# A change to a kernel

A Trainium2 kernel in Tile. Each change is traced through the code before it is run; then its result is given, and at the end why.

## The inputs

From the reference program:

~~~python
D_MODEL = 1024
BATCH = 1
SEQ = 256
DEPTH = 2
HEAD_DIM = 64
D_MIX = D_MODEL
N_HEADS_A = 4
N_HEADS_B = 4
N_HEADS_C = D_MIX // HEAD_DIM - N_HEADS_A - N_HEADS_B
ROPE_DIM = HEAD_DIM // 4
ROPE_THETA = 500000.0
MOBA_BLOCK = 256
MOBA_TOPK = 3
DSA_TOPK = 256
IDX_HEADS = 8
IDX_DIM = 64
Q_BLOCK = 128
D_FF = 2816
N_MOD = 9
RMS_EPS = 1e-6
NEG = -1e30
SPLIT_SIZES = (N_HEADS_A * HEAD_DIM, N_HEADS_A * HEAD_DIM, N_HEADS_A * HEAD_DIM,
               N_HEADS_B * HEAD_DIM, N_HEADS_B * HEAD_DIM, N_HEADS_B * HEAD_DIM,
               IDX_HEADS * IDX_DIM, IDX_DIM, IDX_HEADS,
               N_HEADS_C * HEAD_DIM, N_HEADS_C * HEAD_DIM, N_HEADS_C * HEAD_DIM)
D_IN = sum(SPLIT_SIZES)
DEPTH_2 = 4
N_MIXERS = 3
N_A = (DEPTH_2 + 2) // 3
N_B = (DEPTH_2 + 1) // 3
N_C = DEPTH_2 // 3
EPS = 1e-6
CONV_W = 4
N_MEM = 256
M_D_INNER = 2 * D_MODEL
M_HEAD_DIM = 64
M_HEADS = M_D_INNER // M_HEAD_DIM
M_GROUPS = 8
M_STATE = 128
M_IN = M_D_INNER + M_CONV_DIM + M_HEADS
def setup_inputs(seed=0):
    out = dict(first_inputs(seed))
    for name, value in second_inputs(seed + 1).items():
        if name != "x":
            out[name + "_2"] = value
    return out
def setup_inputs(seed=0):
    import zlib
    import numpy as np
    out = dict(_drawn_inputs(seed))
    spreads = {}
    factors = {'qk_g': 8.0,
     'out_g': 3.321,
     'ln_xattn_2': 8.0,
     'ln_mem_2': 8.0,
     'ln_ffn_2': 2.743,
     'm_conv_b_2': 6.522,
     'm_d_2': 4.96,
     'm_norm_w_2': 3.453,
     'h_lower_bounds_2': 8.0,
     'h_norm_w_2': 7.475,
     'g_a_log_2': 2.693,
     'g_norm_w_2': 8.0,
     'f_conv_b_2': 8.0}
    for name, (base, spread) in spreads.items():
        noise = np.random.default_rng([zlib.crc32(name.encode()), seed]).standard_normal(out[name].shape)
        drawn = base * np.exp(spread * noise) if base else spread * noise
        out[name] = __import__('jax').numpy.asarray(drawn.astype(out[name].dtype))
    for name, factor in factors.items():
        out[name] = (out[name] * factor).astype(out[name].dtype)
    return out
~~~

## The kernel

This version passes the check below. Parts that the changes do not touch are left out, as marked.

~~~python
from contextlib import ExitStack, contextmanager
import numpy as np
import concourse.bass as bass
import concourse.tile as tile
from concourse import mybir
F32 = mybir.dt.float32
F32R = mybir.dt.float32r
BF16 = mybir.dt.bfloat16
AF = mybir.ActivationFunctionType
OP = mybir.AluOpType
AX = mybir.AxisListType
PSUM = bass.MemoryType.PSUM
P = 128
T = 256
D = 1024
KC = D // P
FF = 2816
DEPTH = 2
DEPTH2 = 4
EPS = 1e-6
BIG = -1e30
COLS = [
    ("ln_mem", 32), ("norm_g", 48), ("b_ada", 144), ("out_g", 16),
    ("ln_mix", 32), ("ln_xattn", 32), ("ln_ffn", 32), ("final", 8),
    ("m_conv_w", 256), ("m_conv_b", 64), ("m_dt_bias", 2), ("m_a_log", 2), ("m_d", 32),
    ("m_norm_w", 32), ("h_lb", 32), ("h_norm_w", 1), ("g_conv_w", 128), ("g_a_log", 1),
    ("g_dt_bias", 1), ("g_norm_w", 1), ("f_conv_w", 264), ("f_conv_b", 88),
]
NMEM = 32
COFF, NCOL = {}, 0
for _n, _w in COLS:
    COFF[_n] = NCOL
    NCOL += _w
CONSTS = ["ident", "upper", "lstrict", "ntri", "tri64", "ctri64", "block64", "supper"]
# ... lines 35 to 37 left out
    same = (r // 64) == (c // 64)
# ... lines 39 to 56 left out
def _prepare(i):
    i = {k: np.ascontiguousarray(np.asarray(v)) for k, v in i.items()}
    def cols(a):
        return a.reshape(-1, P).T
    def pad(a):
        out = np.zeros((a.shape[0], P), a.dtype)
        out[:, : a.shape[1]] = a
        return out.T
    def pad32(a):
        out = np.zeros((a.shape[0], P), a.dtype)
        out[:, 32 : 32 + a.shape[1]] = a
        return out.T
    def up(w, order=None):
        lead, n = w.shape[:-2], w.shape[-1]
        w = w.reshape(-1, KC, P, n // P, P)
        if order is not None:
            w = w[:, :, :, order]
        nb = w.shape[3]
        w = w.reshape(-1, KC, P, nb // 2, 2 * P).transpose(0, 3, 2, 1, 4)
        return np.ascontiguousarray(w).reshape(*lead, nb // 2, P, KC * 2 * P)
    def down(w):
        lead, k = w.shape[:-2], w.shape[-2]
        w = w.reshape(-1, k // 256, 2, P, D).transpose(0, 1, 3, 2, 4)
        return np.ascontiguousarray(w).reshape(*lead, k // 256, P, 2 * D)
    def wide(w):
        lead, n = w.shape[:-2], w.shape[-1]
        w = w.reshape(-1, 2, 4, P, n).transpose(0, 1, 3, 2, 4)
        return np.ascontiguousarray(w).reshape(*lead, 2, P, 4 * n)
    def flat(w):
        lead, n = w.shape[:-2], w.shape[-1]
        w = w.reshape(-1, KC, P, n).transpose(0, 2, 1, 3)
        return np.ascontiguousarray(w).reshape(*lead, P, KC * n)
# ... lines 89 to 122 left out
    order = [b for g in range(8) for b in (16 + 2 * g, 17 + 2 * g, 32 + g, 40 + g, 2 * g, 2 * g + 1)]
    o["min"] = up(w[..., : 48 * P], order)
    o["mdt"] = flat(pad128(w[..., 48 * P :]))
    o["mout"] = down(i["m_out_w_2"])
# ... lines 127 to 135 left out
    o["gab"] = flat(pad128(np.concatenate([w[..., 6144:6160], z16, w[..., 6160:6176]], axis=-1)))
    o["gout"] = down(i["g_out_w_2"])
    w = i["f_up_2"]
    o["fg"], o["fu"], o["fd"] = up(w[..., :FF]), up(w[..., FF:]), down(i["f_down_2"])
    return o
def _shape_like(prepared):
    return {k: v.shape for k, v in prepared.items()}
class Normed:
    def __init__(self, net, e, sums, cols=False, out=None):
        self.net, self.e, self.sums, self.cols, self.out, self.r, self.then = net, e, sums, cols, out, None, None
    def finish(self):
        self.r = self.net.rstd(self.sums, self.cols, self.out)
        if self.then is not None:
            self.then()
class Net:
    def __init__(self, tc, a, out):
        self.tc, self.nc, self.a, self.out = tc, tc.nc, a, out
        self.es = ExitStack()
        pool = lambda name, bufs, **k: self.es.enter_context(tc.tile_pool(name=name, bufs=bufs, **k))
# ... lines 155 to 157 left out
        self.hp = pool("act", 1)
        self.tp = None
        self.ps = pool("ps", 2, space=PSUM)
        self.dp = pool("dram", 1, space=bass.MemoryType.DRAM)
        self.side = []
        self.pieces, self.share, self.first, self.r0 = 2, 0, False, None
        self.chain, self.linked = False, None
        self.table, self.used, self.loaded = None, [], None
# ... lines 166 to 168 left out
    def phase(self, name):
        before = self.tp
        with self.tc.tile_pool(name=self.name(name), bufs=2, reuse_waits="tile") as p:
            self.tp = p
            yield
        self.tp = before
    def name(self, s):
        self.n += 1
        return f"{s}{self.n}"
    def t(self, shape, tag, dtype=F32, bufs=None, pool=None):
        pool = pool or self.tp
        k = {} if bufs is None else {"bufs": bufs}
        return pool.tile(list(shape), dtype, tag=tag, name=self.name(tag), **k)
    def bank(self, tag, bufs):
        return self.ps.tile([P, 512], F32, tag=tag, name=self.name(tag), bufs=bufs)
    def acc_bank(self):
        return self.bank("acc", 4)
    def up_bank(self):
        return self.bank("up", 2)
    def ms_bank(self):
        return self.bank("ms", 2)
    def col(self, name, k=0, w=1):
        o = COFF[name] + k
        return self.cols[:, o : o + w]
    def split(self, src, hi, lo, engine=None):
        a = self.nc.scalar.activation(hi, src, AF.Copy)
        return a, (engine or self.nc.vector).tensor_tensor(lo, src, hi.bitcast(F32), op=OP.subtract)
    def slab(self, src, n=2048):
# ... lines 197 to 202 left out
        for k in range(0, n, m):
            if self.first:
                self.nc.sync.dma_start(w[:, k : k + m], src[:, k : k + m])
            e = self.nc.gpsimd if n - k <= self.share * m else self.nc.vector
            s = self.split(w[:, k : k + m], hi[:, k : k + m], lo[:, k : k + m], e)
            if self.slabs == 2:
# ... lines 209 to 212 left out
    def up_slab(self, src):
        h, l = self.slab(src)
        return h.rearrange("p (k n) -> p k n", k=KC), l.rearrange("p (k n) -> p k n", k=KC)
    def down_slab(self, src):
        h, l = self.slab(src)
        return h.rearrange("p (k n) -> p k n", k=2), l.rearrange("p (k n) -> p k n", k=2)
    def mm(self, out, lhsT, rhs, start, stop):
        self.link(self.nc.tensor.matmul(out, lhsT=lhsT, rhs=rhs, start=start, stop=stop, skip_group_check=True))
    def link(self, ins):
        if self.chain:
            self.after(ins, self.linked)
        self.linked = ins
    @contextmanager
    def chained(self):
        before, self.chain = self.chain, True
        yield
        self.chain = before
    def mm3(self, out, a, b, start, stop):
        self.mm(out, a[0], b[0], start, False)
        self.mm(out, a[0], b[1], False, False)
        self.mm(out, a[1], b[0], False, stop)
    def transpose(self, out, src, n=P):
        self.link(self.nc.tensor.transpose(out, src, self.ident[:n, :n]))
    def rsqrt(self, out, src, scale):
        self.act(out, src, AF.Ln, bias=self.eps, scale=scale)
        self.act(out, out, AF.Exp, scale=-0.5)
    def newton(self, r, src, scale, n):
        nc = self.nc
        v, w = self.t([P, n], "nwv"), self.t([P, n], "nww")
        nc.vector.tensor_scalar(v, src, scale, EPS, op0=OP.mult, op1=OP.add)
        nc.vector.tensor_tensor(w, r, r, op=OP.mult)
        nc.vector.tensor_tensor(w, w, v, op=OP.mult)
        nc.vector.tensor_scalar(w, w, -0.5, 1.5, op0=OP.mult, op1=OP.add)
        nc.vector.tensor_tensor(r, r, w, op=OP.mult)
    def after(self, ins, before):
        if before is not None:
            self.tc.add_manual_dep(
                ins.ins, before.ins.name,
                mybir.DependencyInfo(mybir.DependencyClass.NoSync, mybir.DependencyReason.DATA), reason="order",
            )
        return ins
    def act(self, out, src, func, **k):
        name = "silu_and_others" if func == AF.Silu else "natural_log_exp_and_others"
        if name != self.table:
            self.loaded = self.nc.scalar.preload_act_table_set(name)
            for ins in self.used:
                self.after(self.loaded, ins)
            self.table, self.used = name, []
        self.used.append(self.after(self.nc.scalar.activation(out, src, func, **k), self.loaded))
    def silu(self, out, src, bias=0.0):
        self.act(out, src, AF.Silu, bias=bias)
    def load_cols(self):
        k = COFF["ln_mem"] + NMEM
        self.nc.sync.dma_start(self.cols[:, k:], self.a["cols"][:, k:])
    def load_first(self):
        self.cols = self.cp.tile([P, NCOL], F32, name="cols")
        k = COFF["ln_mem"] + NMEM
        self.nc.sync.dma_start(self.cols[:, :k], self.a["cols"][:, :k])
    def tables(self):
        self.x = None
        self.memr, self.memr_tile = None, self.cp.tile([P, T + 2], F32, name="memr")
        self.keys = [self.dp.tile([P, KC * T], F32, name=f"memk{i}") for i in range(DEPTH2)]
        self.values = [self.dp.tile([P, 2 * D], F32, name=f"memv{i}") for i in range(DEPTH2)]
    def load_x(self):
        self.x = self.cp.tile([P, KC, T], F32, name="xT")
        self.nc.sync.dma_start(self.x, self.a["xT"].rearrange("p (k t) -> p k t", k=KC))
    def start_consts(self):
        nc, c = self.nc, self.cp
        self.ones = c.tile([P, P], F32, name="ones")
        nc.vector.memset(self.ones, 1.0)
        self.nones = c.tile([P, P], F32, name="nones")
        nc.vector.memset(self.nones, -1.0)
        self.eps = c.tile([P, 1], F32, name="eps")
        nc.vector.memset(self.eps, EPS)
        self.one = c.tile([P, 1], F32, name="one")
        nc.vector.memset(self.one, 1.0)
        self.silu_c = None
        self.mod = c.tile([P, DEPTH, 72], F32, name="mod")
        self.modA = c.tile([P, DEPTH, 3, 8], F32, name="modA")
        self.modG = c.tile([P, DEPTH, 3, 8], F32, name="modG")
    def load_consts(self):
        nc, a, c = self.nc, self.a, self.cp
        nk = len(CONSTS) * P
        k = c.tile([P, nk + 64], F32, name="consts")
# ... lines 297 to 300 left out
        self.qkg = c.tile([P, DEPTH, 4, 64], F32, name="qkg")
        nc.sync.dma_start(self.qkg, a["qkg"].rearrange("p (l k d) -> p l k d", l=DEPTH, k=4))
        self.identb = c.tile([P, P], BF16, name="identb")
        nc.vector.tensor_copy(self.identb, self.ident)
        self.causb = c.tile([P, P], BF16, name="causb")
# ... lines 306 to 308 left out
        self.strictb = c.tile([P, P], BF16, name="strictb")
# ... lines 310 to 346 left out
    def run_side(self, n=1):
        for _ in range(n):
            if self.side:
                self.ada_slab(*self.side.pop(0))
    def need(self, l, chunk):
        while any(s[0] == l and s[1] // 4 == chunk for s in self.side):
            self.run_side()
    def mod_cols(self, l, i):
        nc = self.nc
        self.need(l, 3 * i)
        self.need(l, 3 * i + 1)
        m = self.mod[:, l].rearrange("p (i j n) -> p i j n", i=3, j=3)
        A = self.modA[:, l, i]
        nc.vector.scalar_tensor_tensor(
            A, m[:, i, 1], 1.0, self.col("norm_g", (l * 3 + i) * 8, 8), op0=OP.add, op1=OP.mult
        )
        return A, m[:, i, 0]
    def mod_gate(self, l, i, f):
        self.need(l, 3 * i + 2)
        m = self.mod[:, l].rearrange("p (i j n) -> p i j n", i=3, j=3)
        if f == 1.0:
            return m[:, i, 2]
        G = self.modG[:, l, i]
        self.nc.vector.tensor_scalar(G, m[:, i, 2], f, None, op0=OP.mult)
        return G
# ... lines 372 to 386 left out
    def sums_of(self, x):
        q = None
        for b in range(4):
            q = self.square_sums(b, x, q)
        return q
    def rstd(self, parts, cols=False, r=None):
        n = T + 2 if cols else T
        ss = self.ms_bank()[:, :n]
        for k, v in enumerate(parts):
            self.mm(ss[:, :T], self.ones, v, k == 0, k == 2)
        if cols:
            for t in range(2):
                for k, v in enumerate(parts):
                    self.mm(ss[:, T + t : T + t + 1], v[:, t * P : (t + 1) * P], self.ones[:, :1], False, k == 2)
        r = (self.t([P, T + 2], "nr", pool=self.hp) if r is None else r)[:, :n]
        self.rsqrt(r, ss, 1.0 / D)
        return r
# ... lines 404 to 419 left out
    def norm(self, gain, cols=False):
        e = [self.t([P, KC, T], "h" + k, F32R, pool=self.hp) for k in "hl"]
        return Normed(self, e, self.parts_of(self.x, gain, *e), cols)
    def norm_shift(self, gain, shift):
        nc, x = self.nc, self.x
        self.ep = self.tc.tile_pool(name=self.name("early"), bufs=1, side="right", reuse_waits="tile")
# ... lines 426 to 431 left out
        def rest():
            for n in range(KC):
                y = self.t([P, T], "hy", pool=self.hp, bufs=2)
                z = self.t([P, T], "hz")
                (nc.gpsimd if n % 3 else nc.vector).tensor_tensor(z, x[:, n], e.r, op=OP.mult)
                nc.scalar.activation(y, z, AF.Identity, bias=shift[:, n : n + 1], scale=gain[:, n : n + 1])
                self.split(y, h[0][:, n], h[1][:, n])
# ... lines 439 to 444 left out
    def early_done(self):
        self.ep.__exit__(None, None, None)
    def scale(self, out, ps, r):
        n = out.shape[1]
        self.nc.vector.tensor_tensor(
            out, ps.rearrange("p (b t) -> p b t", b=n), r[:, :T].unsqueeze(1).to_broadcast([P, n, T]), op=OP.mult
        )
    def project(self, src, n, tag, bufs=2, bank=None):
        w = self.up_slab(src)
        ps = (bank or self.up_bank)()
        self.up_pair([ps[:, :T], ps[:, T:]], w, n)
        y = self.t([P, 2, T], tag, bufs=bufs)
        self.scale(y, ps, n.r)
        return y
    def accs(self):
        b = [self.acc_bank() for _ in range(4)]
        return [b[n // 2][:, (n % 2) * T : (n % 2 + 1) * T] for n in range(8)]
    def down_step(self, acc, w, j, g, first, last, banks=range(4)):
        for n in [2 * b + k for b in banks for k in range(2)]:
            c = slice(n * P, (n + 1) * P)
            self.mm3(acc[n], (w[0][:, j, c], w[1][:, j, c]), g, first and n % 2 == 0, last)
    def down_pair(self, acc, w, g, first, last):
        for banks in [range(b, b + 1) for b in range(4)] if last else [range(4)]:
            for j in range(2):
                self.down_step(acc, w, j, g(j), first and j == 0, last and j == 1, banks)
    def up_block(self, out, w, j, h, first, last=True):
        c = slice(j * P, (j + 1) * P)
        for k in range(KC):
            self.mm3(out, (w[0][:, k, c], w[1][:, k, c]), (h[0][:, k], h[1][:, k]), first and k == 0, last and k == KC - 1)
# ... lines 474 to 490 left out
    def split_act(self, g, tag="g"):
        hi = self.t([P, T], tag + "h", F32R)
        lo = self.t([P, T], tag + "l", F32R)
        self.split(g, hi, lo)
        return hi, lo
    def residual(self, acc, gate=None):
        for n in range(8):
            if gate is None:
                self.nc.vector.tensor_tensor(self.x[:, n], acc[n], self.x[:, n], op=OP.add)
            else:
                self.nc.vector.scalar_tensor_tensor(
                    self.x[:, n], acc[n], gate[:, n : n + 1], self.x[:, n], op0=OP.mult, op1=OP.add
                )
# ... lines 504 to 506 left out
        def step(s, g):
            w = self.down_slab(down[s])
            self.down_pair(acc, w, lambda j: [x[:, j * T : (j + 1) * T] for x in g], s == 0, s == ns - 1)
# ... lines 510 to 554 left out
        acc = self.glu(part, a["w2"][l, i], lambda s: self.run_side(1 + s % 2))
        self.residual(acc, self.mod_gate(l, 2 * i, 0.5))
    def proj_tokens(self, name, l, n, h):
        return self.proj_tokens_from(self.a[name][l], n, h)
    def proj_tokens_from(self, src, n, h):
        ps = [self.up_bank()[:, :n] for _ in range(2)]
        for q in range(2):
            self.proj_half(ps, src, n, h, q)
        return ps
    def proj_half(self, ps, src, n, h, q):
        w = self.slab(src[q], 4 * n)
        wh, wl = (v.rearrange("p (k n) -> p k n", k=4) for v in w)
        for t in range(2):
            c = slice(t * P, (t + 1) * P)
            for k in range(4):
                kk = 4 * q + k
                self.mm3(ps[t], (h[0][:, kk, c], h[1][:, kk, c]), (wh[:, k], wl[:, k]), kk == 0, kk == KC - 1)
# ... lines 572 to 584 left out
    def tok_slab(self, l, n, h, out):
        ps = self.up_bank()
        self.proj_pair(ps, self.up_slab(self.a["wtok"][l, n]), h)
        self.nc.scalar.activation(out, ps.rearrange("p (t n) -> p t n", t=2), AF.Copy)
# ... lines 589 to 724 left out
    def head_norm(self, bank, l, p, oh, ol):
        nc = self.nc
        ps = bank[:, :T]
        sq = self.t([P, 2, T], "nsq", pool=self.hp, bufs=2)[:, 0]
        nc.scalar.activation(sq, ps, AF.Square)
        ss = bank[:, T:]
        self.mm(ss, self.block64, sq, False, True)
        r = self.t([P, T], "rstd", pool=self.hp, bufs=2)
        self.rsqrt(r, ss, 1.0 / 64)
        y = self.t([P, T], "hy", pool=self.hp, bufs=2)
        nc.vector.scalar_tensor_tensor(y, ps, self.col("out_g", l * 8 + p), r, op0=OP.mult, op1=OP.mult)
        self.split(y, oh[:, p], ol[:, p])
# ... lines 737 to 797 left out
    def mem_load(self):
        m = self.t([P, KC, T], "mem", bufs=1)
        src = self.a["memT"].rearrange("p (k t) -> p k t", k=KC)
        for k in range(0, KC, 2):
            self.nc.sync.dma_start(m[:, k : k + 2], src[:, k : k + 2])
        return m
# ... lines 804 to 826 left out
    def proj_pair(self, ps, w, h):
        for t in range(2):
            c = slice(t * P, (t + 1) * P)
            for k in range(KC):
                self.mm3(
                    ps[:, t * T : (t + 1) * T], (h[0][:, k, c], h[1][:, k, c]), (w[0][:, k], w[1][:, k]),
                    t == 0 and k == 0, k == KC - 1,
                )
# ... lines 835 to 846 left out
            def go(*hs):
                for h in hs:
                    next(heads[h], None)
# ... lines 850 to 852 left out
            def down(s, j):
                self.down_step(acc, w[s], j, (oh[:, 2 * s + j], ol[:, 2 * s + j]), s == 0 and j == 0, False)
# ... lines 855 to 880 left out
        ps = self.up_bank()
# ... lines 882 to 931 left out
    def softplus(self, out, v, bias, n, tag):
        nc = self.nc
        e = self.t([P, T], tag)[:n]
        nc.scalar.activation(out, v, AF.Identity, bias=bias)
        nc.scalar.activation(e, out, AF.Abs)
        self.act(e, e, AF.Exp, scale=-1.0)
        self.act(e, e, AF.Ln, bias=self.one[:n])
        nc.vector.scalar_tensor_tensor(out, out, 0.0, e, op0=OP.max, op1=OP.add)
    def mamba(self, i):
# ... lines 941 to 944 left out
        ps = self.up_bank()[:, :T]
# ... lines 946 to 968 left out
        at = self.t([32, T], "mat", bufs=1)
        nc.vector.tensor_scalar(at[:, :P], sm[:32, 128:256], -1.0, None, op0=OP.mult)
        nc.vector.tensor_copy(at[:, P:], sm[:32, 256:384])
        ad = self.dp.tile([32, T], F32, name=self.name("mad"))
# ... lines 973 to 992 left out
    def out_proj(self, w, gh, gl, n, gate=None):
        acc = self.accs()
        for s in range(n):
            ws = self.down_slab(w[s])
            self.down_pair(acc, ws, lambda j: (gh[:, 2 * s + j], gl[:, 2 * s + j]), s == 0, s == n - 1)
        self.residual(acc, gate)
    def mamba_project(self, ia, g, k, n):
        y = self.project(self.a["min"][ia, 3 * g + k], n, ("mps", "mps", "mz")[k], bank=(self.up_bank, self.acc_bank)[k % 2])
        if k == 2:
            return y
        blks = ((2 * g, 2 * g + 1), (16 + g, 24 + g))[k]
        v, y = y, self.t([P, 2, T], ("mx", "mbc")[k])
        for b in range(2):
            self.conv(
                v[:, b], "m_conv_w", ia * 128, 4, 32, blks[b], y[:, b], self.col("m_conv_b", ia * 32 + blks[b])
            )
        return y
    def mamba_group(self, ia, g, v, tail, dk, ns, ad, mask, yh, yl):
# ... lines 1011 to 1014 left out
        for y in v:
            self.silu(y, y)
        tr = self.ms_bank()
        for t in range(2):
            for b in range(2):
# ... lines 1020 to 1025 left out
        )
        cb = self.ms_bank()
        self.mm(cb[:, 0:256], bc[:, 0, 0:P], bc[:, 1], True, True)
        self.mm(cb[:, 256:384], bc[:, 0, P:], bc[:, 1, P:], False, True)
# ... lines 1030 to 1033 left out
        y = self.t([P, 2, T], "my")
        yp = self.acc_bank()
        ms = []
        for k in range(4):
            hd = 4 * g + k
            m = self.t([P, 384], "mm", bufs=4)
            nc.vector.tensor_scalar(m[:, :T], d[:, k], ns[:, 0, hd : hd + 1], 0.0, op0=OP.add, op1=OP.min)
            nc.vector.tensor_scalar(m[:, T:], d[:, k, P:], ns[:, 1, hd : hd + 1], 0.0, op0=OP.add, op1=OP.min)
            self.act(m, m, AF.Exp)
            nc.vector.tensor_tensor(m, m, cbs, op=OP.mult)
# ... lines 1044 to 1059 left out
        def finish():
            ss = self.ms_bank()[:, :T]
            self.mm(ss, self.ones, sq[:, 0], True, True)
            r = self.t([P, T], "rstd", pool=self.hp, bufs=2)
            self.rsqrt(r, ss, 1.0 / 256)
            for b in range(2):
                f = self.t([P, T], "hy", pool=self.hp, bufs=2)
                k = 2 * g + b
                nc.vector.scalar_tensor_tensor(
                    f, y[:, b], self.col("m_norm_w", ia * 16 + k), r, op0=OP.mult, op1=OP.mult
                )
                self.split(f, yh[:, k], yl[:, k])
        yield finish
    def hgrn(self, i):
# ... lines 1074 to 1076 left out
        mx = self.t([P, 8], "lbm", bufs=1)
        nc.vector.tensor_tensor(mx, lbs[:, 0], lbs[:, 1], op=OP.max)
        for l in range(2, DEPTH2):
            nc.vector.tensor_tensor(mx, mx, lbs[:, l], op=OP.max)
        le = self.t([P, DEPTH2, 8], "lbe", bufs=1)
        nc.vector.tensor_tensor(le, lbs, mx.unsqueeze(1).to_broadcast([P, DEPTH2, 8]), op=OP.subtract)
# ... lines 1083 to 1110 left out
    def hgrn_pair(self, p, n, lb, ln1, v, zeroed, yh, yl):
# ... lines 1112 to 1116 left out
        self.act(e, f, AF.Exp, scale=-1.0)
        nc.gpsimd.tensor_scalar(e, e, 1e35, 0.0, op0=OP.min, op1=OP.max)
        n1, n2 = self.t([P, 512], "hn1"), self.t([P, 512], "hn2")
        for j in range(2):
# ... lines 1121 to 1125 left out
        nc.vector.scalar_tensor_tensor(u, f, -1.0, n2, op0=OP.mult, op1=OP.subtract)
        tr = self.ms_bank()
        for b in range(4):
            self.transpose(tr[:, b * P : (b + 1) * P], n1[:, b * P : (b + 1) * P])
        lt = self.t([P, 512], "hlt")
        nc.scalar.activation(lt, tr, AF.Copy)
        gc = self.acc_bank()
        for b in range(4):
            c = slice(b * P, (b + 1) * P)
# ... lines 1135 to 1153 left out
        self.silu(gs, gs)
        tr = self.ms_bank()
        for b in range(4):
            self.transpose(tr[:, b * P : (b + 1) * P], kc[:, b * P : (b + 1) * P])
        kt = self.t([P, 2, 2, P], "hkt")
        nc.vector.tensor_copy(kt, tr.rearrange("p (h t k) -> p h t k", h=2, t=2))
        am = self.acc_bank()
        kf, ks, qs = (zeroed[:, 1 + k] for k in range(3))
        half = lambda x, k: x.rearrange("p (c z s) -> p c z s", z=2, s=32)[:, :, k]
        nc.vector.tensor_copy(half(kf, 0), half(kc, 0))
        nc.vector.tensor_copy(half(ks, 1), half(kc, 1))
        nc.vector.tensor_copy(half(qs, 1), half(qc, 1))
        for b in range(4):
            c = slice(b * P, (b + 1) * P)
            self.mm(am[:, c], kf[:, c], qc[:, c], b == 0, False)
            self.mm(am[:, c], ks[:, c], qs[:, c], False, True)
        att = zeroed[:, 0].rearrange("p (h t s) -> p h t s", h=2, t=2)
        mask = self.tri64.bitcast(mybir.dt.uint32)
        for b in range(4):
            nc.vector.copy_predicated(att[:, b // 2, b % 2], mask, am[:, b * P : (b + 1) * P])
        o = self.acc_bank()
        for j in range(2):
            hd = 2 * p + j
            for t in range(2):
                self.mm(
                    o[:, j * T + t * P : j * T + (t + 1) * P], v[:, t, hd * P : (hd + 1) * P], att[:, j, t],
                    j == 0 and t == 0, False,
                )
        st = None
        for c in range(3):
            rows = slice(64 * (c % 2), 64 * (c % 2) + 64)
            up = self.acc_bank()[:, :256].rearrange("p (h v) -> p h v", h=2)
            for j in range(2):
                hd = 2 * p + j
# ... lines 1188 to 1200 left out
        nc.scalar.activation(sq, o, AF.Square)
        ss = self.ms_bank()
        self.mm(ss, self.ones, sq, True, True)
        rs = self.t([P, 512], "hrs")
# ... lines 1205 to 1210 left out
    def gdn(self, i):
        nc, a = self.nc, self.a
        h = self.norm(self.col("ln_mix", 8 * i, 8))
        d = {
# ... lines 1215 to 1219 left out
            "rec": self.dp.tile([8, P, 8, P], F32, name="grec"),
        }
        self.pieces = 4
        with self.chained(), self.phase("gvalues"):
            self.gp = self.tp
            vt, z = {}, {}
            keys = [self.gdn_key(n, h, d) for n in range(8)]
            values = [self.gdn_value(n, h, vt, z) for n in range(16)]
            half = self.gdn_halves(keys, values)
            with self.phase("gkeys"):
                self.share = 1
                gates = self.gdn_gates(h, d)
                turns = {1: [gates], 4: [gates], 5: [gates]}
                for n in range(0, 8, 2):
                    for k, g in ((6, n), (6, n + 1), (8, n), (9, n + 1)):
                        turns.setdefault(2 * n + k, []).append(keys[g])
                for k in range(22):
                    next(half)
                    for g in turns.get(k, []):
                        next(g, None)
            self.share = 2
            with self.phase("gsolve"):
                for k, _ in enumerate(self.gdn_solve(d)):
                    if k % 2:
                        next(half)
            with self.phase("gcombine"):
                for r in range(2):
                    for k in range(5):
                        for q in self.gdn_combine_groups(d, r, k):
                            next(q)
                        if k % 2 == 0:
                            next(half)
            with self.phase("gheads"):
                acc, y = None, {}
                heads = [self.gdn_head(n, vt, z, d, y) for n in range(16)]
                w = None
                for k in range(40):
                    for n in range(max(0, (k - 4) // 2), min(15, k // 2) + 1):
                        next(heads[n], None)
                    if k < 8:
                        if k > 2:
                            next(half, None)
                    else:
                        n, q = divmod(k - 8, 2)
                        if k == 8:
                            acc = self.accs()
                        if q == 0 and n % 2 == 0:
                            w = self.down_slab(a["gout"][0, n // 2])
                        self.down_step(acc, w, n % 2, y[n], n == 0, n == 15, range(2 * q, 2 * q + 2))
                self.residual(acc)
        self.pieces, self.share = 2, 0
    def gdn_halves(self, keys, values):
        turned = []
        for g in (keys, values):
            for n in range(0, len(g), 2):
                a, b = g[n : n + 2]
                next(a)
                yield
                next(a)
                yield
                next(b)
                for x in turned:
                    next(x, None)
                yield
                next(b)
                next(a)
                next(b)
                turned = [a, b] if g is values else []
                yield
        for x in turned:
            next(x, None)
        yield
    def gdn_project(self, src, h):
        w = self.up_slab(src)
        ps = self.up_bank()
        if h.r is None:
            self.up_pair([ps[:, :T], ps[:, T:]], w, h)
            yield
        else:
            self.up_block(ps[:, :T], w, 0, h.e, True)
            yield
            self.up_block(ps[:, T:], w, 1, h.e, False)
        y = self.t([P, 2, T], "gpr", pool=self.gp)
        self.scale(y, ps, h.r)
        return y
    def gdn_gates(self, h, d):
        nc = self.nc
        w = [x.rearrange("p (k n) -> p k n", k=KC) for x in self.slab(self.a["gab"][0], KC * P)]
        ps = self.up_bank()[:, :T]
        self.up_block(ps, w, 0, h.e, True)
        gb = self.t([48, T], "ggb", bufs=1)
# ... lines 1311 to 1316 left out
        self.act(e, e, AF.Ln, bias=self.one[32:48])
        nc.vector.scalar_tensor_tensor(g, g, 0.0, e, op0=OP.max, op1=OP.add)
        na = self.t([48, 1], "gna", bufs=1)[32:]
        self.act(na, self.col("g_a_log")[32:48], AF.Exp)
        nc.vector.tensor_scalar(g, g, na, -1.0, op0=OP.mult, op1=OP.mult)
        yield
        tr = self.ms_bank()
        for t in range(2):
            self.transpose(tr[:, 48 * t : 48 * t + 48], gb[:, t * P : (t + 1) * P], 48)
# ... lines 1326 to 1328 left out
        self.act(beta, gk[:, :, 0:16], AF.Exp, scale=-1.0)
        nc.vector.tensor_scalar(beta, beta, 1e35, 1.0, op0=OP.min, op1=OP.add)
        nc.vector.reciprocal(beta, beta)
        yield
        sm = self.ms_bank()
        self.mm(sm[:, 0:16], self.lstrict, gt[:, 0], True, True)
        self.mm(sm[:, 16:32], self.upper, gt[:, 1], False, True)
# ... lines 1336 to 1338 left out
    def gdn_key(self, n, h, d):
# ... lines 1340 to 1348 left out
        yield
        ss = self.ms_bank()
        self.mm(ss, self.ones, sq.rearrange("p b t -> p (b t)"), True, True)
        r = self.t([P, 512], "grs", bufs=1)
# ... lines 1353 to 1366 left out
        rec = self.t([P, 8, P], "grec")
        kk = self.acc_bank()
        for t in range(2):
            self.mm(kk[:, t * T : (t + 1) * T], kq[:, t, 0], kq[:, t].rearrange("p b s -> p (b s)"), t == 0, True)
        k4 = kk.rearrange("p (t b s) -> p t b s", t=2, b=2)
        dp = self.acc_bank()
        self.mm(dp, self.lstrict, gm.rearrange("p j t s -> p (j t s)"), True, False)
        for k in range(4):
            self.mm(dp[:, k * P : (k + 1) * P], self.causb, self.identb, False, k == 3)
        ep = self.acc_bank()[:, :T]
        self.mm(ep, self.ones, gm[:, :, 1], True, True)
        tr = self.ms_bank()
        self.transpose(tr[:, :P], kq[:, 0, 0])
        km = self.t([P, 2, P], "gkm", bufs=1)
# ... lines 1381 to 1393 left out
        nc.gpsimd.tensor_tensor(
            rec[:, 0:4].rearrange("p (j t) s -> p j t s", j=2), dc, km.unsqueeze(1).to_broadcast([P, 2, 2, P]), op=OP.mult
        )
        nc.gpsimd.tensor_tensor(rec[:, 4:6], ec, kq[:, 1, 1].unsqueeze(1).to_broadcast([P, 2, P]), op=OP.mult)
        nc.sync.dma_start(d["rec"][n], rec)
    def gdn_solve(self, d):
        nc = self.nc
        u, y = (self.t([P, 32, 32], "g" + k, bufs=1) for k in "uy")
        yf = y.rearrange("p c r -> p (c r)")
        nc.gpsimd.memset(yf, 0.0)
        nc.gpsimd.memset(yf[:, 0:1024:33], 1.0)
        blocks = [slice(32 * b, 32 * b + 32) for b in range(4)]
        for b in blocks:
            nc.vector.transpose(u[b], d["pt"][b, :, b].rearrange("r n c -> r c n"))
        yield
        cut = 23
        for j in range(31, 0, -1):
            for k, (e, c0, c1) in enumerate(((nc.vector, max(j, cut), 32), (nc.gpsimd, j, cut))):
                n = c1 - c0
                if n > 0:
                    sh = [P, n, j]
                    m = self.t([P, 256], f"gyt{k}", bufs=1)[:, : n * j].rearrange("p (c r) -> p c r", c=n)
                    e.tensor_tensor(
                        m, u[:, j : j + 1, 0:j].to_broadcast(sh), y[:, c0:c1, j : j + 1].to_broadcast(sh), op=OP.mult
                    )
                    e.tensor_tensor(y[:, c0:c1, 0:j], y[:, c0:c1, 0:j], m, op=OP.subtract)
            yield
        for b in blocks:
            nc.vector.transpose(d["pt"][b, :, b].rearrange("r n c -> r c n"), y[b])
        yield
    def gdn_combine_groups(self, d, r, k):
        if k == 0:
            self.groups = [self.gdn_combine(d, 4 * r + q) for q in range(4)]
        return self.groups
    def gdn_combine(self, d, q):
        nc, pt = self.nc, d["pt"]
        blk = lambda b: slice(32 * b, 32 * b + 32)
        n4 = slice(4 * q, 4 * q + 4)
        w = self.acc_bank()
        for n in range(4):
            self.transpose(w[:, n * P : (n + 1) * P], pt[:, 4 * q + n])
        at = self.t([P, 4, P], "gat", bufs=4)
        nc.scalar.activation(at, w.rearrange("p (n s) -> p n s", n=4), AF.Copy)
        yield
        w4 = lambda k: w[:, k * P : (k + 1) * P].rearrange("p (n c) -> p n c", n=4)
        w8 = lambda k: w[:, k * T : (k + 1) * T].rearrange("p (n c) -> p n c", n=4)
        qs = self.t([P, 4, 32], "gqs", bufs=4)
        pairs = [(blk(2 * z), blk(2 * z + 1)) for z in range(2)]
        for ri, rj in pairs:
            for n in range(4):
                self.mm(w4(0)[rj, n], pt[ri, 4 * q + n, rj], at[ri, n, ri], True, True)
        for _, rj in pairs:
            nc.scalar.activation(qs[rj], w4(0)[rj], AF.Copy)
        yield
        for z, (ri, rj) in enumerate(pairs):
            for n in range(4):
                self.mm(w4(1)[ri, n], qs[rj, n], pt[rj, 4 * q + n, rj], True, True)
                if z == 0:
                    self.mm(w4(2)[rj, n], pt[rj, 4 * q + n, rj], qs[rj, n], True, True)
        for z, (ri, rj) in enumerate(pairs):
            nc.vector.tensor_scalar(pt[ri, n4, rj], w4(1)[ri], -1.0, None, op0=OP.mult)
            if z == 0:
                nc.vector.tensor_scalar(at[rj, :, ri], w4(2)[rj], -1.0, None, op0=OP.mult)
        yield
        lo, up = slice(0, 64), slice(64, 128)
        q2 = self.t([P, 4, 64], "gq2", bufs=4)
        for n in range(4):
            self.mm(w8(0)[up, n], pt[lo, 4 * q + n, up], at[lo, n, lo], True, True)
        nc.scalar.activation(q2[up], w8(0)[up], AF.Copy)
        yield
        for n in range(4):
            self.mm(w8(1)[lo, n], q2[up, n], pt[up, 4 * q + n, up], True, True)
        nc.vector.tensor_scalar(pt[lo, n4, up], w8(1)[lo], -1.0, None, op0=OP.mult)
        yield
    def gdn_value(self, n, h, vt, zs):
        nc = self.nc
        y = yield from self.gdn_project(self.a["gin"][0, 8 + n], h)
        v = self.t([P, T], "gv", pool=self.gp)
        self.conv(y[:, 0], "g_conv_w", 0, 4, 32, 16 + n, v)
        yield
        self.silu(v, v)
        z = self.t([P, T], "gz", bufs=15, pool=self.gp)
        self.silu(z, y[:, 1])
        yield
        tr = self.ms_bank()[:, :T]
        for t in range(2):
            self.transpose(tr[:, t * P : (t + 1) * P], v[:, t * P : (t + 1) * P])
        x = self.t([P, 2, P], "gvt", bufs=14, pool=self.gp)
        nc.scalar.activation(x, tr.rearrange("p (t s) -> p t s", t=2), AF.Copy)
        vt[n], zs[n] = x, z
    def gdn_head(self, n, vts, zs, d, out):
        nc = self.nc
        if n % 2 == 0:
            rec = self.t([P, 8, P], "grec")
            nc.sync.dma_start(rec, d["rec"][n // 2])
            d["now"] = rec
        rec, vt = d["now"], vts[n]
        att, q1 = rec[:, 2 * (n % 2) : 2 * (n % 2) + 2], rec[:, 4 + n % 2]
        k1, k0 = rec[:, 6], rec[:, 7]
        beta = lambda t: d["beta"][:, t, n : n + 1]
        b = self.acc_bank() if n < 2 else (self.ms_bank, self.up_bank)[n % 2]()
        x0, s1, ks, x1 = (b[:, k * P : (k + 1) * P] for k in range(4))
        o, ss = b[:, :T], b[:, T:]
        vn = [self.t([P, P], f"gvn{t}") for t in range(2)]
        ve = self.t([P, P], "gve")
        self.mm(x0, d["pt"][:, 2 * n], vt[:, 0], True, True)
        nc.vector.tensor_scalar(ve, x0, d["bend"][:, n : n + 1], None, op0=OP.mult)
        nc.scalar.activation(vn[0], x0, AF.Copy, scale=beta(0))
        yield
        self.mm(s1, k0, ve, False, True)
        self.mm(o[:, :P], vn[0], att[:, 0], True, False)
        st = self.t([P, P], "gst")
        nc.scalar.activation(st, s1, AF.Copy)
        yield
        self.mm(ks, k1, st, False, True)
        self.mm(o[:, P:], st, q1, False, False)
        vp = self.t([P, P], "gvp")
        nc.vector.scalar_tensor_tensor(vp, ks, d["eg"][:, 16 + n : 17 + n], vt[:, 1], op0=OP.mult, op1=OP.add)
        yield
        self.mm(x1, d["pt"][:, 2 * n + 1], vp, False, True)
        nc.scalar.activation(vn[1], x1, AF.Copy, scale=beta(1))
        yield
        self.mm(o[:, P:], vn[1], att[:, 1], False, True)
        sq = self.t([P, 2, T], "nsq", pool=self.hp, bufs=2)[:, 0]
        nc.scalar.activation(sq, o, AF.Square)
        yield
        self.mm(ss, self.ones, sq, True, True)
        r = self.t([P, T], "rstd", pool=self.hp, bufs=2)
        self.rsqrt(r, ss, 1.0 / P)
        y = self.t([P, T], "hy", pool=self.hp, bufs=2)
        nc.vector.scalar_tensor_tensor(y, o, self.col("g_norm_w"), r, op0=OP.mult, op1=OP.mult)
        nc.gpsimd.tensor_tensor(y, y, zs[n], op=OP.mult)
        out[n] = [self.t([P, T], "gy" + k, F32R, bufs=3) for k in "hl"]
        self.split(y, *out[n])
    def conv(self, ps, name, k0, width, nblk, blk, out, bias=None):
        nc = self.nc
        w = lambda j: self.col(name, k0 + j * nblk + blk)
        if bias is None:
            nc.scalar.activation(out, ps, AF.Copy, scale=w(width - 1))
        else:
            nc.scalar.activation(out, ps, AF.Identity, bias=bias, scale=w(width - 1))
        for j in range(1, width):
            nc.vector.scalar_tensor_tensor(
                out[:, j:], ps[:, : T - j], w(width - 1 - j), out[:, j:], op0=OP.mult, op1=OP.add
            )
    def conv_glu(self, i, more=False):
        a = self.a
        n = self.norm(self.col("ln_ffn", 8 * i, 8))
        def part(s, g):
            gate = self.project(a["fg"][i, s], n, "fgs")
            up = self.project(a["fu"][i, s], n, "fus")
            s1 = self.t([P, 2, T], "s1")
            for j in range(2):
                blk = 2 * s + j
                self.conv(gate[:, j], "f_conv_w", i * 66, 3, 22, blk, s1[:, j], self.col("f_conv_b", i * 22 + blk))
            self.silu(s1, s1)
            self.nc.vector.tensor_tensor(g, up, s1, op=OP.mult)
        kv = self.kv(i + 1) if more else iter(())
        def side(s):
            if s >= 2:
                next(kv, None)
        self.residual(self.glu(part, a["fd"][i], side))
    def final(self):
        nc, q = self.nc, None
# ... lines 1558 to 1568 left out
    def store(self, y):
        self.nc.sync.dma_start(self.out.rearrange("p (k t) -> p k t", k=KC), y)
    def run(self, stages):
# ... lines 1572 to 1576 left out
        def kv(n):
            self.load_first()
            m = self.mem_load() if mem else None
            for i in range(n if mem else 0):
                yield from self.kv(i, m)
            yield
        if not first:
            with self.phase("start"):
                self.start(kv(1))
        if first:
            with self.tc.tile_pool(name="ada", bufs=1) as self.ap:
                self.side = [(s[1], k) for s in stages if s[0] == "ada" for k in range(8 * s[2], min(8 * s[2] + 8, 36))]
                first = [s for s in first if s[0] != "ada"]
                for k, s in enumerate(first):
                    with self.phase(s[0]):
                        if k == 0:
                            self.start(kv(3))
# ... lines 1594 to 1597 left out
        for s in second:
            with self.phase(s[0]):
                if s[0] == "xa":
                    self.cross(s[1])
                elif s[0] == "cf":
                    self.conv_glu(s[1], s[1] == 2 and ("xa", s[1] + 1) in stages)
                elif s[0] == "mix":
                    getattr(self, ("mamba", "hgrn", "gdn")[s[1] % 3])(s[1])
# ... lines 1606 to 1610 left out
STAGES = [("ada", l, g) for l in range(DEPTH) for g in range(5)]
STAGES += [s for l in range(DEPTH) for s in (("ffn", l, 0), ("att", l), ("ffn", l, 1))]
STAGES += [("mem",)] + [s for i in range(DEPTH2) for s in (("mix", i), ("xa", i), ("cf", i))] + [("final",)]
def kernel(**inputs):
# ... lines 1615 to 1618 left out
    aps = {
        k: nc.dram_tensor(k, v.shape, mybir.dt.from_np(v.dtype), kind="ExternalInput").ap() for k, v in arrays.items()
    }
    out = nc.dram_tensor("out_0_dram", (P, KC * T), F32, kind="ExternalOutput").ap()
    with tile.TileContext(nc) as tc:
        Net(tc, aps, out).run(STAGES)
    r = run_bass_kernel_spmd(nc, [arrays], core_ids=[0])
# ... lines 1626 to 1628 left out
~~~

## The check

Each version is built for the chip and then run in the instruction-level simulator with its race detector on. The run must end, and the outputs must be finite and agree with the reference within bounds. A version can fail by a data race, a semaphore race, a deadlock, NaN or inf, wrong values, a read of memory that it has not written, or a refusal by the build. The simulator fills memory that was never written with NaN and refuses most reads of bytes that still belong to an earlier tile. Tile gives a tile its slot at its first write; tiles of one tag take their slots in the order in which the code first writes them, while other ready work may be reordered; a deadlock over slots is found when the kernel is built.

## Change 1, to the kernel above

~~~diff
--- before.py
+++ after.py
@@ -1237,36 +1237,40 @@
                     next(half)
                     for g in turns.get(k, []):
                         next(g, None)
-            self.share = 2
+            self.share = 3
             with self.phase("gsolve"):
                 for k, _ in enumerate(self.gdn_solve(d)):
                     if k % 2:
                         next(half)
+                for _ in range(6):
+                    next(half)
+            self.share = 1
             with self.phase("gcombine"):
-                for r in range(2):
-                    for k in range(5):
-                        for q in self.gdn_combine_groups(d, r, k):
-                            next(q)
-                        if k % 2 == 0:
-                            next(half)
-            with self.phase("gheads"):
-                acc, y = None, {}
-                heads = [self.gdn_head(n, vt, z, d, y) for n in range(16)]
-                w = None
-                for k in range(40):
-                    for n in range(max(0, (k - 4) // 2), min(15, k // 2) + 1):
-                        next(heads[n], None)
-                    if k < 8:
-                        if k > 2:
-                            next(half, None)
-                    else:
-                        n, q = divmod(k - 8, 2)
-                        if k == 8:
-                            acc = self.accs()
-                        if q == 0 and n % 2 == 0:
-                            w = self.down_slab(a["gout"][0, n // 2])
-                        self.down_step(acc, w, n % 2, y[n], n == 0, n == 15, range(2 * q, 2 * q + 2))
-                self.residual(acc)
+                pool = self.tp
+                groups = [self.gdn_combine(d, q, pool) for q in range(8)]
+                for _ in range(5):
+                    for q in groups[:4]:
+                        next(q)
+                    next(half, None)
+                for _ in half:
+                    pass
+                with self.phase("gheads"):
+                    acc, w, y = None, None, {}
+                    heads = [self.gdn_head(n, vt, z, d, y) for n in range(16)]
+                    for k in range(39):
+                        for n in range(max(0, (k - 4) // 2), min(15, k // 2) + 1):
+                            next(heads[n], None)
+                        if k < 5:
+                            for q in groups[4:]:
+                                next(q)
+                        if k >= 7:
+                            n, q = divmod(k - 7, 2)
+                            if k == 7:
+                                acc = self.accs()
+                            if q == 0 and n % 2 == 0:
+                                w = self.down_slab(a["gout"][0, n // 2])
+                            self.down_step(acc, w, n % 2, y[n], n == 0, n == 15, range(2 * q, 2 * q + 2))
+                    self.residual(acc)
         self.pieces, self.share = 2, 0
     def gdn_halves(self, keys, values):
         turned = []
@@ -1406,7 +1410,7 @@
         for b in blocks:
             nc.vector.transpose(u[b], d["pt"][b, :, b].rearrange("r n c -> r c n"))
         yield
-        cut = 23
+        cut = 20
         for j in range(31, 0, -1):
             for k, (e, c0, c1) in enumerate(((nc.vector, max(j, cut), 32), (nc.gpsimd, j, cut))):
                 n = c1 - c0
@@ -1421,23 +1425,19 @@
         for b in blocks:
             nc.vector.transpose(d["pt"][b, :, b].rearrange("r n c -> r c n"), y[b])
         yield
-    def gdn_combine_groups(self, d, r, k):
-        if k == 0:
-            self.groups = [self.gdn_combine(d, 4 * r + q) for q in range(4)]
-        return self.groups
-    def gdn_combine(self, d, q):
+    def gdn_combine(self, d, q, pool):
         nc, pt = self.nc, d["pt"]
         blk = lambda b: slice(32 * b, 32 * b + 32)
         n4 = slice(4 * q, 4 * q + 4)
         w = self.acc_bank()
         for n in range(4):
             self.transpose(w[:, n * P : (n + 1) * P], pt[:, 4 * q + n])
-        at = self.t([P, 4, P], "gat", bufs=4)
+        at = self.t([P, 4, P], "gat", bufs=4, pool=pool)
         nc.scalar.activation(at, w.rearrange("p (n s) -> p n s", n=4), AF.Copy)
         yield
         w4 = lambda k: w[:, k * P : (k + 1) * P].rearrange("p (n c) -> p n c", n=4)
         w8 = lambda k: w[:, k * T : (k + 1) * T].rearrange("p (n c) -> p n c", n=4)
-        qs = self.t([P, 4, 32], "gqs", bufs=4)
+        qs = self.t([P, 4, 32], "gqs", bufs=4, pool=pool)
         pairs = [(blk(2 * z), blk(2 * z + 1)) for z in range(2)]
         for ri, rj in pairs:
             for n in range(4):
@@ -1456,7 +1456,7 @@
                 nc.vector.tensor_scalar(at[rj, :, ri], w4(2)[rj], -1.0, None, op0=OP.mult)
         yield
         lo, up = slice(0, 64), slice(64, 128)
-        q2 = self.t([P, 4, 64], "gq2", bufs=4)
+        q2 = self.t([P, 4, 64], "gq2", bufs=4, pool=pool)
         for n in range(4):
             self.mm(w8(0)[up, n], pt[lo, 4 * q + n, up], at[lo, n, lo], True, True)
         nc.scalar.activation(q2[up], w8(0)[up], AF.Copy)
@@ -1472,13 +1472,13 @@
         self.conv(y[:, 0], "g_conv_w", 0, 4, 32, 16 + n, v)
         yield
         self.silu(v, v)
-        z = self.t([P, T], "gz", bufs=15, pool=self.gp)
+        z = self.t([P, T], "gz", bufs=16, pool=self.gp)
         self.silu(z, y[:, 1])
         yield
         tr = self.ms_bank()[:, :T]
         for t in range(2):
             self.transpose(tr[:, t * P : (t + 1) * P], v[:, t * P : (t + 1) * P])
-        x = self.t([P, 2, P], "gvt", bufs=14, pool=self.gp)
+        x = self.t([P, 2, P], "gvt", bufs=16, pool=self.gp)
         nc.scalar.activation(x, tr.rearrange("p (t s) -> p t s", t=2), AF.Copy)
         vt[n], zs[n] = x, z
     def gdn_head(self, n, vts, zs, d, out):
@@ -1491,7 +1491,7 @@
         att, q1 = rec[:, 2 * (n % 2) : 2 * (n % 2) + 2], rec[:, 4 + n % 2]
         k1, k0 = rec[:, 6], rec[:, 7]
         beta = lambda t: d["beta"][:, t, n : n + 1]
-        b = self.acc_bank() if n < 2 else (self.ms_bank, self.up_bank)[n % 2]()
+        b = (self.ms_bank, self.up_bank)[n % 2]()
         x0, s1, ks, x1 = (b[:, k * P : (k + 1) * P] for k in range(4))
         o, ss = b[:, :T], b[:, T:]
         vn = [self.t([P, P], f"gvn{t}") for t in range(2)]
@@ -1523,7 +1523,7 @@
         y = self.t([P, T], "hy", pool=self.hp, bufs=2)
         nc.vector.scalar_tensor_tensor(y, o, self.col("g_norm_w"), r, op0=OP.mult, op1=OP.mult)
         nc.gpsimd.tensor_tensor(y, y, zs[n], op=OP.mult)
-        out[n] = [self.t([P, T], "gy" + k, F32R, bufs=3) for k in "hl"]
+        out[n] = [self.t([P, T], "gy" + k, F32R) for k in "hl"]
         self.split(y, *out[n])
     def conv(self, ps, name, k0, width, nblk, blk, out, bias=None):
         nc = self.nc
~~~

### Trace

1. The diff, hunk by hunk.
 - `gdn`: `share` 2→3 in gsolve, with six more `next(half)` there, then `share = 1` for the rest.
 - gcombine: `groups[:4]` runs five steps with `next(half, None)`, and `half` is drained.
 - gheads is nested inside gcombine; `groups[4:]` steps run beside the heads for k<5. `down_step` starts at k=7 instead of 8, over 39 trips.
 - `cut` 23→20 in `gdn_solve`.
 - `gdn_combine` takes `pool` for tags gat, gqs, gq2; `gdn_combine_groups` is removed.
 - `gz` bufs 15→16, `gvt` bufs 14→16.
 - Heads 0 and 1 take ms/up banks instead of acc; gyh/gyl fall from three slots to the phase default of two.

2. Is `half` advanced too often or too little? `gdn_halves` yields four times per pair: 4 key pairs give 16, 8 value pairs give 32, and the trailing yield makes 49. gkeys takes 22. `gdn_solve` yields 1+31+1=33 times, and odd k from 1 to 31 gives 16, for a sum of 38. The six bare `next(half)` bring it to 44, none of them at exhaustion. The five in gcombine reach 49, where `for x in turned: next(x, None)` has run for values 14 and 15. `for _ in half` then only ends the generator. So `vt[0..15]` and `zs[0..15]` all exist before head 0, and `vts[n]` cannot raise a KeyError.

3. Do sixteen values need a slot that only a head releases? No head is issued before the drain, so every z and x must be held at once. `gz` has `bufs=16` and `gvt` has `bufs=16`, one slot each. With the old 15 and 14 this order would block; the two raised counts are what close it.

4. `gv` and `gpr` in `gp` have two slots. Value a of the next pair writes `v` in its second `next`, one turn before the `turned` transposes of the previous pair. Can that lock? The previous a's silu is already issued. Its transpose follows only the next b's first `up_block` in the PE chain, and that needs an up bank released by the previous b's `scale`. That scale needs a `gpr` slot whose readers (conv, silu z) are earlier too. Nothing in that path needs the waiting `v`. The added interleaving puts only combine or solve work between, which does not hold `gv` or up banks.

5. `cut = 20`. The scratch is `[P, 256]` with `[:, : n * j]`. Vector: j=31 gives n=1, 31 elements; j=20 gives 12·20=240, the largest; j=21 gives 11·21=231; j=1 gives 12. GpSimd: n=20−j, largest 10·10=100, and n≤0 is skipped for j≥20. Columns j..19 and max(j,20)..31 cover j..31 without overlap, so values are preserved, and each column reads only its own `y[:, c, j]` and the shared `u`. All operands are SBUF, which is legal for GpSimd.

6. `share = 3`: `n - k <= self.share * m` sends a suffix of pieces to GpSimd. The piece size is set in left-out lines of `slab`; whichever pieces are chosen, `split` performs the same fp32 subtract on SBUF tiles. The Trainium skill's GPSIMD page warns that consecutive Pool instructions are not a barrier between cores; the operation is elementwise on the same partitions, so each core reads only its own share, and Tile places waits against ACT and PE.

7. Which acc banks are live? `acc` has four. `groups[:4]` hold one each through five steps, since `gdn_combine` has five yields and the fifth `next` issues the last `nc.vector.tensor_scalar(pt[lo, n4, up], ...)`. `groups[4:]` take the four in step k=0 of gheads, after those readers, and end at k=4. `accs()` is called at k=7. Heads no longer take acc, so four groups cannot collide with heads 0 and 1. At every point the earlier holder's releasing reads are already issued and need nothing later on the PE chain.

8. Head banks: even heads use ms, odd heads up, two slots each. The trip range `max(0, (k - 4) // 2)` to `k // 2` gives head n the six trips k=2n..2n+5. Live even heads are n and n+2; head n+4 starts at 2n+8, after 2n+5. At k=4 heads 0, 1, 2 hold ms, up, ms. The previous users in `half` are all issued by then, and their evacuations go to owned `gvt` or `gpr` slots. No hang here.

9. PSUM bits in the new banks: x0 starts with `True` and clears the bank; s1 (columns 128:256) overwrites; `o[:, :P]` with `True` clears again, so `o[:, P:]` with `False` overwrites the s1 columns after `st` was copied. The Trainium skill's PSUM page states that such a first matmul clears the bits of its bank and later ones overwrite where clear. This holds for any bank, so moving heads 0 and 1 leaves no stale sum. Tile serializes the engine reads in one bank.

10. Are `pt` blocks combined before a head reads them? Group q covers `4 * q` to `4 * q + 3`, which is heads 2q and 2q+1. Heads 0..7 need groups 0..3, finished in gcombine. Heads 8..15 need groups 4..7, issued by k=4, while head 8 starts at k=16. The overlap of `pt` writes with head reads at k<5 is on different indices, and Tile orders any true overlap.

11. Two slots for gyh/gyl. `y[n]` is written at k=2n+5 and read by `down_step` at k=7+2n and 8+2n. `y[n+2]` is written at 2n+9. At k=7, `y[0]` and `y[1]` are live; at k=9, head 2 reuses slot 0 after the k=8 reads. Middle, n=7: read at 21 and 22, `y[9]` at 23. Last: k=38 gives `divmod(31, 2)` = (15, 1), and head 15 ended at 35. `w` is loaded on even n with q=0 and used with `n % 2` for the next head, so indices agree.

12. gat slots: four, in the gcombine pool, which stays open because gheads is nested. Group 4's `at` follows group 0's last read in `w8(0)` of its fourth step. `pool=pool` matches the signature of `t`, and no caller of the removed `gdn_combine_groups` is printed.

13. Space: gz and gvt add 1+2 KiB for the whole gvalues phase. gheads now sits on gcombine's 8+2+4=14 KiB, less 2 KiB from gy: about 15 KiB more than gheads had. The gkeys peak, slab pool and `d` tiles are partly left out, so the total cannot be formed; this remains the open risk.

14. Weighing: every slot rotation, generator count and index agrees. The riskiest new access is `y[n+2]` into a two-slot gy, closed by the reads ending at k=2n+8. The forecast is a pass, with a refusal for lack of SBUF space as the main alternative.

Verdict before the run: it passes the check (chance of passing: 77 in 100).

### Result

The version passed the check.

## Why change 1 passed

A near version deadlocked:

~~~text
DeadlockException: Deadlock detected!
Tile grec3266_27088 (needed by I-27089, InstDMACopy from kernel.py::1489) is waiting for a slot of tag 'grec' of pool 'gheads3205' (bufs=2); all of that tag's slots are held by grec3206_26782, grec3236_26975.
Tile gz3200_26747 (needed by I-26748, InstActivation from kernel.py::262) is waiting for a slot of tag 'gz' of pool 'gvalues2826' (bufs=15); all of that tag's slots are held by gz2987_25294, gz2988_25297, gz3027_25527, gz3028_25530, gz3053_25703, gz3054_25706, gz3086_25900, gz3087_25903, gz3120_26100, gz3121_26103, gz3146_26280, gz3147_26283, gz3164_26432, gz3165_26435, gz3199_26744.
[cut]
~~~

From that version to this one:

~~~diff
--- before.py
+++ after.py
@@ -15,5 +15,4 @@
 D = 1024
 KC = D // P
-GDN_LATE = 6
 FF = 2816
 DEPTH = 2
@@ -1244,5 +1243,5 @@
                     if k % 2:
                         next(half)
-                for _ in range(GDN_LATE):
+                for _ in range(6):
                     next(half)
             self.share = 1
@@ -1474,5 +1473,5 @@
         yield
         self.silu(v, v)
-        z = self.t([P, T], "gz", bufs=15, pool=self.gp)
+        z = self.t([P, T], "gz", bufs=16, pool=self.gp)
         self.silu(z, y[:, 1])
         yield
@@ -1480,5 +1479,5 @@
         for t in range(2):
             self.transpose(tr[:, t * P : (t + 1) * P], v[:, t * P : (t + 1) * P])
-        x = self.t([P, 2, P], "gvt", bufs=14, pool=self.gp)
+        x = self.t([P, 2, P], "gvt", bufs=16, pool=self.gp)
         nc.scalar.activation(x, tr.rearrange("p (t s) -> p t s", t=2), AF.Copy)
         vt[n], zs[n] = x, z
@@ -1525,5 +1524,5 @@
         nc.vector.scalar_tensor_tensor(y, o, self.col("g_norm_w"), r, op0=OP.mult, op1=OP.mult)
         nc.gpsimd.tensor_tensor(y, y, zs[n], op=OP.mult)
-        out[n] = [self.t([P, T], "gy" + k, F32R, bufs=3) for k in "hl"]
+        out[n] = [self.t([P, T], "gy" + k, F32R) for k in "hl"]
         self.split(y, *out[n])
     def conv(self, ps, name, k0, width, nblk, blk, out, bias=None):
~~~

The riskiest point is that all sixteen `gz` and `gvt` tiles are written before head 0 is issued: `for _ in half:` drains first. A `gz` slot is released only by a head's `nc.gpsimd.tensor_tensor(y, y, zs[n], op=OP.mult)`. The lines that keep it right are `bufs=16` on `gz` and `bufs=16` on `gvt`.

The near version had 15 and 14. Its message shows one `gz` tile waiting at I-26748 with all fifteen slots held, so the sixteenth `silu(z, y[:, 1])` needs head 0's multiply. That multiply follows head 0's `rsqrt`, whose `Ln` needs a table load, and `act` puts that load behind every used silu with `self.after(self.loaded, ins)`, the blocked one included. The cycle closes. The `grec` wait does not follow from this cycle alone: its two slots belong to heads 0 to 3, and the matmuls of heads 0 and 1 that read the first record all come before their `rsqrt`. It is likely a consequence of the second cycle, below, in which head 0 gets no bank.

With fourteen `gvt` slots a second cycle is likely: transposes 14 and 15 keep both `ms` banks until copied to `x`, and head 0 needs one of those banks to release `vt[0]`. The printed part of the message shows no `gvt` wait. No `gvt`-only version is shown.

That a tile gets its slot at its first write comes from the stated check; that the release waits on all readers is inferred, and fits the holders that the message lists.

On a chip. No chip run of this version is shown, and a pass in the simulator leaves that open.

The trace in hindsight. The forecast was right. Step 3 decided it: "one slot each", and its claim that the old 15 and 14 "would block" is what the near run shows for `gz`. It did not trace the cycle through `act`'s table load.

Recounted: 49 yields split as 22, 16, 6 and 5; scratch at most 240 of 256; six trips per head; last `down_step` at k=38; 15 KiB of net growth.

Step 6 rested on the left-out piece size in `slab`, and step 13 on a space total that cannot be formed; the pass settles both for this build. It also settles step 4's `gv` rotation and step 11's two gy slots. No second fault was named.

To carry over. When a change moves every producer of a tag ahead of its first consumer, count the tiles alive at once against `bufs`, and follow the release through added ordering edges such as the activation-table load.
